# A change to a kernel

A Trainium2 kernel in raw Bass. Each change is traced through the code before it is run; then its result is given, and at the end why.

## The inputs

From the reference program:

~~~python
D_MODEL = 1024
BATCH = 1
SEQ = 256
DEPTH = 2
HEAD_DIM = 64
BLOCK = 128
A_HEADS = 8
A_KV_HEADS = 2
WINDOW = 128
B_HEADS = 8
FOX_BIAS_INIT = 3.0
C_HEADS = 8
IDX_HEADS = 4
IDX_DIM = 64
DSA_TOPK_MAX = 256
D_HEADS = 8
MLA_Q_RANK = 256
MLA_KV_RANK = 128
MLA_NOPE = 64
MLA_ROPE = 32
MLA_V = 64
ROPE_THETA = 10000.0
N_EXPERTS = 16
N_GROUPS = 4
EXPERTS_PER_GROUP = N_EXPERTS // N_GROUPS
TOPK_GROUPS = 1
TOPK_EXPERTS = 2
D_FF_EXPERT = 512
LN_EPS = 1e-5
RMS_EPS = 1e-6
ALPHA = (2 * DEPTH) ** 0.25
BETA = (8 * DEPTH) ** -0.25
N_EVEN = (DEPTH + 1) // 2
N_ODD = DEPTH // 2
MIX_WIDTH = A_HEADS * HEAD_DIM + B_HEADS * HEAD_DIM
EVEN_SIZES = (A_HEADS * HEAD_DIM, A_KV_HEADS * HEAD_DIM, A_KV_HEADS * HEAD_DIM,
              B_HEADS * HEAD_DIM, B_HEADS * HEAD_DIM, B_HEADS * HEAD_DIM, B_HEADS)
EVEN_VALUE_SLOTS = (2, 5)
ODD_VALUE_SLOTS = (2,)
N_SUB = 3
HALF_STEP = 0.5
D_FF = 2816
CONV_WIDTH = 4
EPS = 1e-6
LRU_WIDTH = D_MODEL
LRU_HEADS = 8
LRU_C = 8.0
def setup_inputs(seed=0):
    out = dict(first_inputs(seed))
    for name, value in second_inputs(seed + 1).items():
        if name != "x":
            out[name + "_2"] = value
    return out
def setup_inputs(seed=0):
    import zlib
    import numpy as np
    out = dict(_drawn_inputs(seed))
    spreads = {}
    factors = {'even_b_f': 40.008,
     'even_sinks': 2.713,
     'odd_q_norm': 8.0,
     'odd_kv_norm': 8.0,
     'lru_ba_2': 8.0,
     'lru_bx_2': 8.0,
     'ssd_conv_b_2': 3.327,
     'ssd_d_2': 3.231,
     'mlstm_conv_b_2': 2.97,
     'mlstm_norm_g_2': 2.886,
     'mlstm_skip_2': 4.309}
    for name, (base, spread) in spreads.items():
        noise = np.random.default_rng([zlib.crc32(name.encode()), seed]).standard_normal(out[name].shape)
        drawn = base * np.exp(spread * noise) if base else spread * noise
        out[name] = jnp.asarray(drawn.astype(out[name].dtype))
    for name, factor in factors.items():
        out[name] = (out[name] * factor).astype(out[name].dtype)
    return out
~~~

## The kernel

This version passes the check below. Parts that the changes do not touch are left out, as marked.

~~~python
from contextlib import ExitStack
import numpy as np
import concourse.bass as bass
from concourse import mybir
ALU = mybir.AluOpType
ACT = mybir.ActivationFunctionType
F32 = mybir.dt.float32
F32R = mybir.dt.float32r
AX = mybir.AxisListType
P = 128
T = 256
TT = T // P
D = 1024
KD = D // P
# ... lines 15 to 21 left out
NE, DFE = 16, 512
# ... lines 23 to 26 left out
AW = D
# ... lines 28 to 30 left out
DENSE = 4
PACK = 8
# ... lines 33 to 38 stand in the diff
    return [m for m, x in enumerate(MOD_POINTS) if x == (i, at)]
N_UNIT = 2 * DENSE + NE - DENSE
def moe_pieces():
    order = []
    for i in range(NE):
        order += [(i, "up", 0), (i, "up", 1), (i, "gate", 0), (i, "gate", 1)]
        downs = {0: [], DENSE - 1: [(DENSE - 2, 0), (DENSE - 2, 1), (DENSE - 1, 0)],
                 DENSE: [(DENSE - 1, 1)]}.get(i, [(i - 1, 0), (i - 1, 1)])
# ... lines 47 to 56 left out
PC = 256
EVEN_SPANS = [(0, 256), (256, 1024), (1024, 1792), (1792, 2304)]
HYB_SPANS = [(1024, 1792), (1792, 2560), (4096, 4624), (2560, 3328), (3328, 4096), (0, 768), (768, 1024)]
C_ID, C_NEGW, C_NEGC, C_CAUS, C_TRIT, C_BD, C_COS, C_SIN, C_TIE, C_QSC, NCONST = np.cumsum(
# ... lines 61 to 65 left out
        self.name, self.kind, self.n, self.u, self.cb, self.ub, self.v2, self.me = name, kind, n, u, cb, ub, v2, me
# ... lines 67 to 69 left out
        self.pieces, self.used, self.n_proj, self.before = [], [], 0, None
# ... lines 71 to 73 left out
        self.kind, self.h, self.scale, self.at, self.q, self.k, self.v = kind, h, scale, at, q, k, v
# ... lines 75 to 83 left out
    for kind, first in GROUPS[name]:
# ... lines 85 to 137 left out
def make_plan(a):
    items, plan = [], []
    def project(r, w, spans=None, pc=PC):
        src = w.rearrange("(k p) n -> p k n", p=P)
        for lo, hi in spans or [(lo, min(lo + PW, w.shape[1])) for lo in range(0, w.shape[1], PW)]:
# ... lines 143 to 145 left out
        r.n_proj = len(r.pieces)
    def by_tile(r):
# ... lines 148 to 154 left out
    def output(r, w):
        src = w.rearrange("(k p) n -> p k n", p=P)
        for k in range(0, w.shape[0] // P, 4):
            r.pieces += [(len(items), D, k2, D, 2) for k2 in (0, 2)]
            items.append([(a0 * D, (a1 - a0, D), src[:, k + a0:k + a1, :]) for a0, a1 in ((0, 2), (2, 3), (3, 4))])
    u = chunks = units = v2 = moes = steps = splits = norms = used = pieces = 0
    for name in STAGES:
        r = Stage(name=name, kind=name.rstrip("01"), n=len(items), u=u, cb=chunks, ub=units, v2=v2, me=moes)
        r.wb, r.pb, r.sb = used, pieces, splits
# ... lines 164 to 197 stand in the diff
                used += 1
                r.forget_used = used
            used += -(-r.pieces[p][3] // P) if name in ("hyb", "mlstm") and p < r.n_proj else 1
            r.used.append(used)
        used += 1 if r.kind == "moe" else CH * r.items
# ... lines 203 to 205 left out
        if r.kind in ("even", "moe", "odd"):
# ... lines 207 to 209 left out
    for r, after in zip(work, work[1:]):
        after.before = r
    for r, after in zip(plan, plan[1:]):
        r.scaled_by_pool = r.kind in ("even", "moe", "odd") and after.kind in ("even", "moe", "odd")
    return items, plan, v2
def program(nc, a, out):
    items, plan, v2_end = make_plan(a)
    with ExitStack() as ctx:
        sems = {}
        def S(name):
            if name not in sems:
                sems[name] = ctx.enter_context(nc.semaphore(name))
            return sems[name]
        def sb(name, shape, dt=F32):
            return ctx.enter_context(nc.sbuf_tensor(name, shape, dt))
        ring = sb("ring", [P, SLOTS, SLOT])
        X = sb("X", [P, TT, D])
        XN = sb("XN", [P, TT, D])
        XT = sb("XT", [P, KD, T])
        ROWB = sb("ROWB", [P, 2, D])
        CON = sb("CON", [P, NCONST])
# ... lines 231 to 246 left out
        WGH, WGL = (sb(n, [P, 2, 2 * KD * P], F32R) for n in ("WGH", "WGL"))
        WTH, WTL = (sb(n, [P, KD * 16], F32R) for n in ("WTH", "WTL"))
        XTB = sb("XTB", [P, 2, KD, T], F32R)
        XTH, XTL = XTB[:, 0, :, :], XTB[:, 1, :, :]
# ... lines 251 to 260 left out
        PS = ctx.enter_context(nc.psum_tensor("PS", [P, 8, 512], F32))
# ... lines 262 to 306 left out
        SCR = carve(A1 + 5120 + MW, MW)
# ... lines 308 to 346 left out
        ZH = carve(4096, 8, T)
# ... lines 348 to 365 left out
        ZM = carve(4144, 16, T)
# ... lines 367 to 375 left out
        SPX = [XN[0:4, 1, i * T:(i + 1) * T] for i in range(4)] + [EM[0:4, 0:T], PM[0:4, 0:T]]
# ... lines 377 to 416 left out
        TILE_OF = {r.name: [(p, j) for p in range(r.n_proj) for j in range(-(-r.pieces[p][3] // P))]
# ... lines 418 to 435 left out
        def piece(r, p):
            n, width, c, w, k = r.pieces[p]
            b = (p + len(r.pieces)) % 2
            if k == KD:
                raw = ring[:, n % SLOTS, 0:KD * width].rearrange("p (k w) -> p k w", k=KD)[:, :, c:c + w]
            else:
                raw = ring[:, n % SLOTS, 0:4 * D].rearrange("p (k w) -> p k w", k=4)[:, c:c + k, :]
            if not r.quarter or p >= r.n_proj:
                flats = [W[:, b, :] for W in (WGH, WGL)]
            elif r.quarter[p] is None:
                flats = [WTH, WTL]
            else:
                half, at = r.quarter[p] // 2, r.quarter[p] % 2 * KD * P
                flats = [W[:, half, at:at + KD * P] for W in (WGH, WGL)]
            hi, lo = (W[:, 0:k * w].rearrange("p (k w) -> p k w", k=k) for W in flats)
            return raw, hi, lo
# ... lines 452 to 461 left out
        def expert_piece(r, p):
            s = p % 6
            raw = ring[:, (r.n + s // 3) % SLOTS, (s % 3) * PIECE:(s % 3 + 1) * PIECE]
            hi, lo = ((WGH[:, 0, :], WGL[:, 0, :]), (WGH[:, 1, :], WGL[:, 1, :]),
# ... lines 466 to 486 left out
        def packed_pair(i):
            x0 = ((i - PACK) // 2 % 2) * P
            src = PS[:, 6:8, :].rearrange("p b (k e s) -> p e (b k) s", k=4, e=2)
# ... lines 490 to 493 left out
        def _(sp):
# ... lines 495 to 510 left out
            def experts(r):
# ... lines 512 to 515 left out
                for p, (i, what, h) in enumerate(MOE_PIECES):
# ... lines 517 to 525 left out
                    if what == "down":
                        src = w_down[e].rearrange("a (c p) n -> p (a c) n", p=P)[:, 2 * h:2 * h + 2, :]
                    else:
                        src = (w_up if what == "up" else w_gate)[e].rearrange("a (k p) n -> p (a k) n", p=P)
                        src = src[:, 4 * h:4 * h + 4, :]
                    raw, _, _ = expert_piece(r, p)
# ... lines 532 to 563 left out
        def _(pool):
# ... lines 565 to 573 left out
            for name, (at, n) in ROWS.items():
                shape = a[name].shape
                names = "abcde"[:len(shape)]
                src = a[name].rearrange(f"{' '.join(names)} -> ({' '.join(names)})").rearrange("(r c) -> r c", c=P)
# ... lines 578 to 584 left out
            pool.wait_ge(S("piece_hi"), 3)
# ... lines 586 to 622 left out
            for n, r in enumerate(plan):
# ... lines 624 to 629 left out
                if r.name == "odd":
                    if r.n:
                        pool.wait_ge(S("w_used"), r.wb)
                    ld(WUQ, a["odd_w_uq"][0].rearrange("(k p) n -> p k n", p=P), "late_load")
                    ld(WUKV, a["odd_w_ukv"][0], "late_load")
                if r.name == "hyb":
                    if r.n:
                        pool.wait_ge(S("w_used"), r.wb)
# ... lines 638 to 649 left out
                if r.scaled_by_pool:
                    pool.wait_ge(S("ln_load"), 32 * (r.ln + 1))
                    pool.wait_ge(S("xt_ps"), 4 * (plan[n + 1].u + 1))
# ... lines 653 to 659 stand in the diff
                    pool.wait_ge(S("scaled"), TT * (r.ln + 1))
                    for t in range(TT):
                        ins = nc.gpsimd.tensor_tensor(X[:, t, :], X[:, t, :], ROWB[:, 1, :], ALU.add)
# ... lines 663 to 673 left out
                if r.name == "mlstm":
                    pool.wait_ge(S("w_used"), r.wb)
                    pool.wait_ge(S("xt_ps"), 4 * (r.u + 1))
                    pool.wait_ge(S("later_load"), 16 * N_LATER)
                    for h in range(4):
                        if h == 2:
                            pool.wait_ge(S("row_ps"), r.v2 + 1)
# ... lines 681 to 689 left out
            if FINAL:
                if plan[-1].ln:
                    pool.wait_ge(S("x_ready"), plan[-1].ln)
# ... lines 693 to 696 left out
        def _(pe):
            mm = nc.tensor.matmul
            def columns():
                pe.wait_ge(S("con_load"), 16)
                pe.wait_ge(S("rows_load"), 16 * N_ROWS[0])
                for t in range(ROW_TILES):
# ... lines 703 to 712 stand in the diff
                            ins = nc.tensor.transpose(PS[:, 4 + j, i * T + t * P:i * T + (t + 1) * P],
# ... lines 714 to 725 stand in the diff
                _, hi, lo = piece(r, p)
                last = p == len(r.pieces) - 1
                by_k = [(k, t) for k in range(2) for t in range(TT)]
                halves = last and r.kind in ("hyb", "mlstm")
                parts = [(k, t, (0, 1)) for k, t in (sorted(by_k, key=lambda x: x[1]) if last else by_k)]
                if halves:
                    parts = parts[:2] + [(k, 1, (h,)) for h in range(2) for k in range(2)]
                for n, (k, t, hs) in enumerate(parts):
                    if last and n == 2:
                        ins.then_inc(S("y0"), 1)
                    if halves and n == 4:
                        ins.then_inc(S("y_half"), 1)
                    for q, (x_, w_) in enumerate(((XTH, hi), (XTH, lo), (XTL, hi))):
                        for h in hs:
                            ins = mm(PSY[:, t, 512 * h:512 * h + 512], x_[:, k0 + k, t * P:(t + 1) * P],
                                     w_[:, k, 512 * h:512 * h + 512], start=p == r.n_proj and k == 0 and q == 0,
                                     stop=last and k == 1 and q == 2, skip_group_check=True)
                ins.then_inc(S("w_used"), 1)
            def project(r, evac):
                for p in range(r.n_proj):
                    w, i, c0 = r.pieces[p][3], p // 3, PC * (p % 3)
# ... lines 747 to 751 left out
                        pe.wait_ge(S("forget"), 1)
                    if c0 == 0 and i >= 2:
# ... lines 754 to 768 stand in the diff
                if j == 0:
                    pe.wait_ge(S("piece_lo"), r.pb + p + 1)
                if f >= banks:
# ... lines 772 to 779 stand in the diff
                ins.then_inc(S("w_used"), 1)
            def attention(r, units):
                groups = GROUPS[r.name]
                first = {i: g for g, (_, i) in enumerate(groups)}
# ... lines 784 to 846 left out
            def forget_gates(r):
                pe.wait_ge(S("small_load"), 16 * N_SMALL)
                pe.wait_ge(S("tm_even"), 1)
                for k in range(KD):
                    ins = mm(PS[0:8, 3, 0:T], WF[:, k, :], XT[:, k, :], start=k == 0, stop=k == KD - 1)
                ins.then_inc(S("w_used"), 1)
            def even(r):
                trn(r.u, X)
                pe.wait_ge(S("xt"), 8 * (r.u + 1))
# ... lines 856 to 859 left out
                trn(r.u + 1, XN)
# ... lines 861 to 867 stand in the diff
                keep_warm(3, 8)
# ... lines 869 to 874 left out
                def dots(h):
                    for t, (c0, c1) in enumerate(BLK):
                        ins = mm(PS[:, 4 + h, c0:c1], QIT[0:HD, h, t * P:(t + 1) * P], QIT[0:HD, 4, 0:c1 - c0],
# ... lines 878 to 907 left out
                attention(r, units_of("odd"))
                trn(r.u + 1, XN)
                pe.wait_ge(S("xt"), 8 * (r.u + 2))
                out_rows(r)
            def hidden_layer(r):
                turn = MOD_TURNS.get(r.name)
                def gate_up(j):
                    pe.wait_ge(S("lo_gu"), r.cb + j + 1)
# ... lines 916 to 929 stand in the diff
                    pe.wait_ge(S("hidden"), r.cb + j + 1)
                def rows(j, t, terms, halves=(0, 1)):
                    last = not exists(r, j, 1)
                    wh, wl, hh, hl = down_buffers(r, j)
                    for q in terms:
                        h_, w_ = ((hh, wh), (hh, wl), (hl, wh))[q]
                        for h in halves:
                            ins = mm(PSY[:, t, 512 * h:512 * h + 512], h_[:, t * P:(t + 1) * P],
                                     w_[:, 512 * h:512 * h + 512], start=j == 0 and q == 0,
                                     stop=last and q == 2, skip_group_check=True)
                    return ins
                def down(j):
                    ready(j)
                    rows(j, 0, (0, 1, 2))
                    rows(j, 1, (0, 1, 2)).then_inc(S("w_used"), 1)
                def last_downs(j):
# ... lines 946 to 954 left out
                    rows(j - 2, 1, (1, 2), (1,)).then_inc(S("w_used"), 1)
                    for i in (j - 1, j, j + 1):
                        rows(i, 1, (0, 1, 2), (1,)).then_inc(S("w_used"), 1)
# ... lines 958 to 984 left out
            def last_sums(r):
                if r.name in LAST_TURN:
                    if r.kind == "ffn":
                        pe.wait_ge(S("xres"), TT + 3 * r.v2 + 1)
                    mod_sums(LAST_TURN[r.name], PS[:, 0 if r.kind == "ffn" else 6, 0:AW // P])
            def gate_row(r, bank=6):
                pe.wait_ge(S("diag"), r.v2 + 1)
                for j in range(2):
                    ins = mm(PS[:, bank + j, :], ONES[:, 0:P],
                             DG[:, 4 * j:4 * j + 4, :].rearrange("p k d -> p (k d)"), start=True, stop=True)
                ins.then_inc(S("row_ps"), 1)
            def moe(r):
                base, units, picks = N_PIECE * r.me, N_UNIT * r.me, (NE - DENSE) * r.me
# ... lines 998 to 1031 left out
                def up_all(i, halves=(0, 1)):
                    for h in halves:
# ... lines 1034 to 1040 stand in the diff
                                pe.wait_ge(S("mod_out"), turn + 1)
                            ins = expand(6 + t if i else 2 + t, i, t, h, w)
# ... lines 1043 to 1045 left out
                def gate_all(i, h):
                    w = weights(i, "gate", h)
                    if h == 0:
                        if i:
                            pe.wait_ge(S("m_htl"), units + unit(i - 1, 1) + 1)
# ... lines 1051 to 1063 left out
                def gate_picked(i):
                    for h in range(2):
                        w = weights(i, "gate", h)
                        if h == 0 and i <= PACK:
                            pe.wait_ge(S("m_htl"), units + unit(i - 1, 1 if i == DENSE else 0) + 1)
                        if h == 0 and i > PACK:
                            pe.wait_ge(S("m_h"), units + unit(i - 1) + 1)
                        ins = expand(4, i, 0, h, w) if i < PACK else expand_packed(4, i, h, w)
                        ins.then_inc(S("m_used"), 1)
                def turned(i, t=0):
                    u = unit(i, t)
                    pe.wait_ge(S("m_h"), units + u + 1)
# ... lines 1076 to 1078 left out
                def down_all(i, halves=(0, 1)):
                    if i == 0:
                        pe.wait_ge(S("m_route"), 5 * r.me + 2)
                    for h in halves:
                        w = weights(i, "down", h)
                        for t in range(TT):
                            u = unit(i, t)
                            pe.wait_ge(S("m_htl"), units + u + 1)
                            for c in range(2):
                                lhs = slice((2 * h + c) * P, (2 * h + c + 1) * P)
                                for q, (h_, m) in enumerate(((HTH, 0), (HTH, 1), (HTL, 0))):
                                    for n in range(2):
                                        ins = mm(PSY[:, t, 512 * n:512 * n + 512], h_[:, u % 2, lhs],
                                                 w[m][:, c, 512 * n:512 * n + 512],
                                                 start=i == 0 and h == 0 and c == 0 and q == 0, stop=False,
                                                 skip_group_check=True)
                        ins.then_inc(S("m_used"), 1)
                def down_picked(i, h):
                    u = unit(i)
                    if h == 0:
                        pe.wait_ge(S("m_htl"), units + u + 1)
# ... lines 1100 to 1168 left out
                def scattered(i):
                    pe.wait_ge(S("m_s"), marked(r, i))
                    pe.wait_ge(S("m_yl"), sums + i - DENSE + 1)
                    for t in range(TT):
                        for y_ in (YH, YL):
                            for n in range(2):
                                ins = mm(PSY[:, t, 512 * n:512 * n + 512], SEL[:, i % 2, t * P:(t + 1) * P],
                                         y_[:, 512 * n:512 * n + 512], start=False, stop=False,
                                         skip_group_check=True)
                    ins.then_inc(S("m_sc"), 1)
                def slot(i):
                    if i == 2:
                        pe.wait_ge(S("m_htl"), units + unit(i - 1) + 1)
# ... lines 1182 to 1197 left out
                for k in range(KD):
                    pe.wait_ge(S("xt"), 8 * r.u + k + 1)
# ... lines 1200 to 1242 left out
                scattered(NE - 2)
                down_last()
# ... lines 1245 to 1261 stand in the diff
                        pe.wait_ge(S("row"), r.v2 + 1)
                    if LRU_AT <= f < LRU_AT + 8:
# ... lines 1264 to 1313 left out
                def squares(g):
                    pe.wait_ge(S("sq"), g + 1)
                    for j in range(4):
# ... lines 1317 to 1323 stand in the diff
                        squares(0)
                        lru_out(2)
# ... lines 1326 to 1331 left out
                        lru_out((h - 5) // 3)
                lru_out(3)
# ... lines 1334 to 1348 stand in the diff
                    if 4 <= f < 20:
                        pe.wait_ge(S("tile_out"), EV_BASE["mlstm"] + f - 3)
# ... lines 1351 to 1395 left out
                def values(h):
                    pe.wait_ge(S("pm"), h + 1)
                    pe.wait_ge(S("v2"), 2 * (h + 1))
                    for t in range(TT):
                        for s in range(t + 1):
                            c0 = s * T if t == s else P
                            ins = mm(PS[:, 4, MW + t:MW + t + 1], PM[:, c0:c0 + P], ONES[:, 0:1],
                                     start=s == 0, stop=s == t)
                    for t in range(TT):
                        for s in range(t + 1):
                            c0 = s * T if t == s else P
                            ins = mm(PS[:, 6 + t, :], PM[:, c0:c0 + P], VM[:, s, :], start=s == 0, stop=s == t)
                    ins.then_inc(S("num_ps"), 1)
                def normed(h):
                    pe.wait_ge(S("hn"), h + 1)
                    pe.wait_ge(S("v2"), 2 * min(h + 2, 4))
# ... lines 1412 to 1421 left out
                    normed(h)
# ... lines 1423 to 1429 stand in the diff
                out_rows(r, 1)
            if plan[0].kind != "even":
                columns()
            for r in plan:
                {"even": even, "odd": odd, "moe": moe, "mod": mod, "ffn": ffn, "hyb": hyb, "mlstm": mlstm}[r.kind](r)
# ... lines 1435 to 1459 left out
        def _(act):
# ... lines 1461 to 1468 left out
            def norm_roots(r):
                for t in range(TT):
# ... lines 1471 to 1473 left out
                    if t == 0 and r.scaled_by_pool:
                        act.wait_ge(S("norm_in"), r.ln + 1)
                        f(X[:, 0, :], X[:, 0, :], ACT.Identity, scale=RSTD[:, 0:1], bias=NMR0).then_inc(S("xn0"), 1)
            def summed(t, cols, dst):
                count["xres"] += 1
                act.wait_ge(S("xres"), count["xres"])
                f(XN[:, t, cols], X[:, t, cols], ACT.Square, scale=D ** -0.5, accum_out=dst).then_inc(S("ssq"), 1)
# ... lines 1481 to 1498 left out
            def trn_out(r, u, mod=False, norm=False):
                for k in range(KD):
                    act.wait_ge(S("xt_ps"), 4 * u + k // 2 + 1)
                    src = PS[:, 4 + k // 2, (k % 2) * T:(k % 2 + 1) * T]
# ... lines 1503 to 1514 left out
            def high(r, p):
# ... lines 1516 to 1530 left out
                raw, hi, _ = piece(r, p)
# ... lines 1532 to 1620 left out
            def odd(r):
# ... lines 1622 to 1662 left out
            def mod_load(r, m):
# ... lines 1664 to 1669 left out
                src = a["ada_w_2"][turn // 9, k * P:(k + 1) * P, AW * (turn % 9):AW * (turn % 9 + 1)]
                act.dma_start(ADW[:, q % 2, :], src).then_inc(S(f"mod_land{q % 2}"), 16)
            def expert_high(r, p):
# ... lines 1673 to 1682 left out
                raw, hi, _ = expert_piece(r, p)
# ... lines 1684 to 1734 left out
            def moe(r):
                base, units, picks = N_PIECE * r.me, N_UNIT * r.me, (NE - DENSE) * r.me
# ... lines 1737 to 1743 left out
                def silu(i, t=0):
                    u = unit(i, t)
                    act.wait_ge(S("m_used"), base + PIECE_AT[i, "gate", 1] + 1)
                    if u >= 2:
                        act.wait_ge(S("m_h"), units + u - 1)
                    f(SGM[:, u % 2, :], PS[:, 4 + t, :], ACT.Silu).then_inc(S("m_unit"), 1)
                def hidden_high(i, t=0):
                    u = unit(i, t)
                    act.wait_ge(S("m_tr"), units + u + 1)
                    f(HTH[:, u % 2, :], PS[:, 4 + t, :], ACT.Copy).then_inc(S("m_unit"), 1)
                def picked_high(i):
                    x0 = (i % 2) * P
                    act.wait_ge(S("m_xg"), picks + pair(i)[-1] - DENSE + 1)
                    if i >= PACK:
                        src, hi, _ = packed_pair(i)
                        f(hi, src, ACT.Copy).then_inc(S("m_xgh"), 2)
# ... lines 1760 to 1782 left out
                def packed_silu(i):
                    act.wait_ge(S("m_tr"), units + unit(i) + 1)
                    f(SGT, PS[:, 4, T:2 * T], ACT.Silu).then_inc(S("m_unit"), 1)
                def packed_high(i):
                    act.wait_ge(S("m_h"), units + unit(i) + 1)
# ... lines 1788 to 1794 left out
                act.wait_ge(S("w_used"), r.wb)
# ... lines 1796 to 1798 left out
                mod_load(r, 1)
                expert_high(r, 2)
# ... lines 1801 to 1807 stand in the diff
                    f(CACT, col("c_2", 0, KD), ACT.Silu).then_inc(S("c_act"), 1)
                after(0, "up", 0)
# ... lines 1810 to 1866 left out
            def ffn(r):
# ... lines 1868 to 1973 left out
            def mlstm(r):
# ... lines 1975 to 1995 left out
                for h in range(4):
# ... lines 1997 to 2012 left out
                    for t, (c0, c1) in enumerate(((0, T), (T, MW))):
                        f(EM[:, c0:c1], PS[:, 4, c0:c1], ACT.Exp, bias=GTOK[:, 0, t, h:h + 1]).then_inc(S("em_exp"), 1)
                    if h == 0:
                        f(ZM, ZM, ACT.Silu).then_inc(S("zm"), 1)
# ... lines 2017 to 2028 left out
        def _(dve):
# ... lines 2030 to 2039 left out
            def tt(out_, x_, y_, op=ALU.mult):
                return V.tensor_tensor(out_, x_, y_, op)
# ... lines 2042 to 2066 left out
            def low(r, p):
                if p >= len(r.pieces):
                    return
                dve.wait_ge(S("piece_hi"), r.pb + p + 1)
                raw, hi, lo = piece(r, p)
                tt(lo, raw, hi.bitcast(F32), ALU.subtract).then_inc(S("piece_lo"), 1)
            def first_low(r, m):
                if r.kind == "moe":
# ... lines 2075 to 2079 left out
            def expert_low(r, p):
                if p >= N_PIECE:
                    return
# ... lines 2083 to 2092 stand in the diff
                def finish(t):
                    inverse(RSTD[:, t:t + 1], SD[:, t:t + 1], r.name, f"ln{t}")
                    if not r.scaled_by_pool:
                        stt(X[:, t, :], X[:, t, :], RSTD[:, t:t + 1], ROWB[:, 1, :], ALU.mult, ALU.add)\
# ... lines 2097 to 2099 left out
                    else:
                        ts(X[:, t, :], X[:, t, :], MV[:, t, 0:1], RSTD[:, t:t + 1], ALU.subtract, ALU.mult)\
                            .then_inc(S("xn1"), 1)
                for t in range(TT):
                    if t == 0:
                        dve.wait_ge(S("y0"), work.index(r) + 1)
                    else:
                        dve.wait_ge(S("w_used"), r.we)
# ... lines 2108 to 2131 left out
            def begin(r):
                for t in range(TT):
                    inverse(RSTD[:, t:t + 1], SD[:, t:t + 1], r.name, f"begin{t}")
                    ts(XN[:, t, :], X[:, t, :], RSTD[:, t:t + 1]).then_inc(S(f"xn{t}"), 1)
# ... lines 2136 to 2142 left out
            def residual(r):
                dve.wait_ge(S("row"), r.v2 + 1)
                for t, cols in ((0, slice(0, D)), (1, slice(0, 512)), (1, slice(512, D))):
                    if t == 0:
                        dve.wait_ge(S("y0"), work.index(r) + 1)
                    elif cols.start == 0:
                        dve.wait_ge(S("y_half"), r.v2 + 1)
                    else:
                        dve.wait_ge(S("w_used"), r.we)
                    c(tt(XN[:, t, cols], PSY[:, t, cols], ROWB[:, 0, cols]))
                    tt(X[:, t, cols], X[:, t, cols], XN[:, t, cols], ALU.add).then_inc(S("xres"), 1)
                dve.wait_ge(S("xres"), TT + 3 * (r.v2 + 1))
# ... lines 2155 to 2240 left out
            def odd(r):
# ... lines 2242 to 2259 left out
                for h in range(4):
                    dve.wait_ge(S("odd_relu"), h + 1)
                    z = (LG, PB)[h // 2][:, h % 2, :]
                    for t, (c0, c1) in enumerate(BLK):
                        before = CON[:, C_CAUS + c0:C_CAUS + c1] if h == 0 else SCR[:, c0:c1]
# ... lines 2265 to 2356 left out
            def split_low(r, j, gate_up):
                b = j % 2
                gu, dn = raw_slot(r, j)
                if gate_up:
                    dve.wait_ge(S("hi_gu"), r.cb + j + 1)
                    high = WGH[:, b, :].bitcast(F32).rearrange("p (k f) -> p k f", f=P)
                    tt(WGL[:, b, :].rearrange("p (k f) -> p k f", f=P), gu, high, ALU.subtract).then_inc(S("lo_gu"), 1)
                else:
                    dve.wait_ge(S("hi_dn"), r.cb + j + 1)
                    high, low_, _, _ = down_buffers(r, j)
                    tt(low_, dn, high.bitcast(F32), ALU.subtract).then_inc(S("lo_dn"), 1)
# ... lines 2368 to 2382 left out
            def hidden_layer(r):
                turn = MOD_TURNS.get(r.name)
                def hidden(j):
# ... lines 2386 to 2392 left out
                    if j >= 2 and exists(r, j, 2):
                        dve.wait_ge(S("w_used"), r.wb + j - 1)
                    _, _, hh, hl = down_buffers(r, j)
                    then(tt(HR[:, b, :], SG[:, b, :], PS[:, 4 + b, T:2 * T]))
                    then(V.tensor_copy(hh, HR[:, b, :]))
                    tt(hl, HR[:, b, :], hh.bitcast(F32), ALU.subtract).then_inc(S("hidden"), 1)
                after = AFTER[r.name] if r.name in AFTER else None
                for j in range(CH * r.items):
# ... lines 2401 to 2408 left out
                    if turn is not None and j % 5 == 0 and 5 <= j <= 15:
                        done = turn + j // 5 - 1
                        dve.wait_ge(S("mod_ps"), done + 1)
                        c(V.tensor_reduce(M8[:, 0:AW // P], PS[:, 6:8, :].rearrange("p b (m n) -> p (b m) n", n=P),
                                          AX.X, ALU.add))
# ... lines 2414 to 2419 left out
                        mod_product(q + 1)
# ... lines 2421 to 2429 stand in the diff
                turn = MOD_TURNS[r.name]
                def after(i, what, h):
                    expert_low(r, PIECE_AT[i, what, h] + 4)
                def hidden(i, t=0):
# ... lines 2434 to 2443 left out
                    if u >= 2:
                        dve.wait_ge(S("m_tr"), units + u - 1)
# ... lines 2446 to 2452 left out
                def picked_low(i):
                    x0 = (i % 2) * P
                    dve.wait_ge(S("m_xgh"), picks + pair(i)[-1] - DENSE + 1)
                    if i >= PACK:
                        src, hi, lo = packed_pair(i)
                        tt(lo, src, hi.bitcast(F32), ALU.subtract).then_inc(S("m_xgl"), 2)
                        return
                    tt(XTL[:, :, x0:x0 + P], PS[:, 6:8, :].rearrange("p b (k s) -> p (b k) s", s=P),
                       XTH[:, :, x0:x0 + P].bitcast(F32), ALU.subtract).then_inc(S("m_xgl"), 1)
# ... lines 2462 to 2574 left out
            def ffn(r):
# ... lines 2576 to 2595 left out
            def conv4(dst, x_, w, b, n, i, sem):
                for k in (2, 1):
                    c(stt(dst, x_[:, k:k + T], col(w, k * n + i), dst, ALU.mult, ALU.add))
                stt(dst, x_[:, 0:T], col(w, i), dst, ALU.mult, ALU.add).then_inc(S(sem), 1)
            def hyb(r):
# ... lines 2601 to 2611 left out
                for f_, k in enumerate(HYB_TILES):
# ... lines 2613 to 2628 left out
                    if f_ == DT_AT:
# ... lines 2630 to 2635 left out
                        dve.wait_ge(S("row_ps"), r.v2 + 1)
# ... lines 2637 to 2655 left out
                def gelu(q):
                    k = 2 * q
                    dve.wait_ge(S("gelu_tanh"), q + 1)
# ... lines 2659 to 2665 stand in the diff
                dve.wait_ge(S("acd"), 1)
                for t in range(TT):
                    for j in range(2):
                        dve.wait_ge(S("xs_ps"), 2 * t + j + 1)
                        tt(XN[:, t, 512 * j:512 * j + 512].rearrange("p (h d) -> p h d", h=8),
# ... lines 2671 to 2710 left out
                def normed(g):
                    inverse(H2_RS[:, g, :], H2_RS[:, g, :], "hyb", g)
                    for k in range(4 * g, 4 * g + 4):
# ... lines 2714 to 2720 stand in the diff
                normed(1)
                low(r, r.n_proj + 6)
                low(r, r.n_proj + 7)
                residual(r)
            def mlstm(r):
# ... lines 2726 to 2746 left out
                x_ = SPX[4]
# ... lines 2748 to 2765 left out
                    dve.wait_ge(S("kq_ps"), h + 1)
                    stt(PM, PS[:, 5, 0:MW], 512 ** -0.5, EM, ALU.mult, ALU.mult).then_inc(S("pm"), 1)
# ... lines 2768 to 2774 stand in the diff
                    dve.wait_ge(S("enm"), 1)
                    den = PS[:, 4, MW:MW + 2]
# ... lines 2777 to 2798 left out
                    for j in range(4):
# ... lines 2800 to 2803 left out
                              XC[:, k, :], ALU.mult, ALU.add))
                        c(tt(ZM[:, k, :], ZM[:, k, :], XC[:, k, :]))
# ... lines 2806 to 2812 stand in the diff
                low(r, r.n_proj + 7)
                modulation(r)
                residual(r)
            def final():
                dve.wait_ge(S("late_load"), 80)
                for t in range(TT):
                    inverse(RSTD[:, t:t + 1], SD[:, t:t + 1], "final", f"begin{t}")
                    stt(XN[:, t, :], X[:, t, :], RSTD[:, t:t + 1], ROWB[:, 1, :], ALU.mult, ALU.mult)\
# ... lines 2821 to 2847 left out
~~~

## The check

Each version is built for the chip and then run in the instruction-level simulator with its race detector on. The run must end, and the outputs must be finite and agree with the reference within bounds. A version can fail by a data race, a semaphore race, a deadlock, NaN or inf, wrong values, a read of memory that it has not written, or a refusal by the build. The simulator fills memory that was never written with NaN and refuses most reads of bytes that still belong to an earlier tile.

## Change 1, to the kernel above

~~~diff
--- before.py
+++ after.py
@@ -33,6 +33,9 @@
 PIECE = 2048
 N_PIECE = 6 * NE
 MOD_SLOTS = (2, 5)
+X_PARTS = [(0, 1), (1, 1), (2, 2), (4, 2), (6, 2)]
+X_OF = [0, 1, 2, 2, 3, 3, 4, 4]
+XS = len(X_PARTS)
 MOD_POINTS = [(1, at) for at in range(6)] + [(2, 2), (2, 3)] + [(3, at) for at in range(6)] + [(4, 4)] * 2 + \
     [(5, 4)] * 2 + [(i, at) for i in (6, 7) for at in (1, 4, 4)]
 def mod_at(i, at):
@@ -164,34 +167,34 @@
         if name == "even":
             project(r, a["even_w_in"][0], EVEN_SPANS)
             output(r, a["w_o"][0])
-            u, units, splits = u + 2, units + 16, splits + KD
+            u, units, splits = u + 2, units + 16, splits + XS + KD // 2
         elif name == "odd":
             project(r, a["odd_w_in"][0])
             output(r, a["w_o"][1])
-            u, units, splits = u + 2, units + 16, splits + KD
+            u, units, splits = u + 2, units + 16, splits + XS + KD // 2
         elif r.kind == "moe":
             r.layer = int(name[-1])
             items.extend([None] * MOE_G)
-            splits += KD // 2
+            splits += XS
             u, moes = u + 1, moes + 1
         elif r.kind == "ffn":
             r.layer, r.i, r.sub = int(name[3]), int(name[4]), 2 * int(name[4])
             r.items, r.hs = FFN_G, steps
             items.extend([None] * FFN_G)
-            splits += KD // 2
+            splits += XS
             u, chunks, v2, steps = u + 1, chunks + CH * FFN_G, v2 + 1, steps + 2 * CH * FFN_G
         elif name == "hyb":
             r.layer, r.sub = 0, 1
             project(r, a["hyb_w_in_2"][0], HYB_SPANS, P)
             by_tile(r)
             output(r, a["hyb_w_out_2"][0])
-            u, v2, splits = u + 1, v2 + 1, splits + 3 * KD // 2
+            u, v2, splits = u + 1, v2 + 1, splits + XS + KD
         elif name == "mlstm":
             r.layer, r.sub = 1, 1
             project(r, a["mlstm_w_up_2"][0], None, P)
             by_tile(r)
             output(r, a["mlstm_w_down_2"][0])
-            u, v2, splits = u + 1, v2 + 1, splits + 3 * KD // 2
+            u, v2, splits = u + 1, v2 + 1, splits + XS + KD
         r.end = len(items)
         for p in range(len(r.pieces)):
             if name == "even" and p == 6:
@@ -653,7 +656,7 @@
                     if plan[n + 1].kind == "moe":
                         pool.wait_ge(S("m_route"), 5 * plan[n + 1].me + 5)
                     else:
-                        pool.wait_ge(S("x_low"), plan[n + 1].sb + KD // 2)
+                        pool.wait_ge(S("x_low"), plan[n + 1].sb + XS)
                     for t in range(TT):
                         nc.gpsimd.tensor_tensor(X[:, t, :], X[:, t, :], ROWB[:, 0, :], ALU.mult)\
                             .then_inc(S("scaled"), 1)
@@ -703,10 +706,12 @@
                     m = min(P, NROWS - t * P)
                     nc.tensor.transpose(PS[:, 4 + t, 0:m], ROWS_IN[0:m, t * P:(t + 1) * P], ID[0:m, 0:m])\
                       .then_inc(S("cols_ps"), 1)
-            def trn(u, src):
+            def trn(u, src, between=0):
                 if u == 0:
                     pe.wait_ge(S("con_load"), 16)
                 for t in range(TT):
+                    if t:
+                        stream(1, between, XTH[:, 0, 0:P], XTH[:, 0, :])
                     pe.wait_ge(S(f"xn{t}"), u + 1)
                     for j in range(4):
                         for i in range(2):
@@ -714,12 +719,26 @@
                                                       src[:, t, (2 * j + i) * P:(2 * j + i + 1) * P], ID)
                         if t == TT - 1:
                             ins.then_inc(S("xt_ps"), 1)
+            def stream(bank, n, w, x):
+                for _ in range(n):
+                    mm(PS[:, bank, 0:T], w, x, start=True, stop=True)
+            def turned_in(r, src):
+                stream(4, {"moe": 74 if r.kind == "ffn" else 24, "ffn": 6}.get(r.before.kind, 25),
+                       XTH[:, 0, 0:P], XTH[:, 0, :])
+                trn(r.u, src, 0 if r.before.kind == "moe" else 3)
+                if r.kind == "ffn":
+                    gate_row(r, 0)
+                    return
+                pe.wait_ge(S("piece_hi"), r.pb + 1)
+                _, hi, _ = piece(r, 0)
+                stream(1, 16 if r.kind == "odd" else 10, hi[:, 0, 0:P],
+                       hi[:, 0, 0:T] if r.kind == "odd" else hi[:, 0:2, 0:P])
             def keep_warm(bank, n):
                 for _ in range(n):
                     nc.tensor.transpose(PS[:, bank, 0:P], ID, ID)
             def out_rows(r, half=0):
                 for q in range(4):
-                    out_piece(r, r.n_proj + 4 * half + q, 2 * q, r.sb + KD // 2 * (1 + half))
+                    out_piece(r, r.n_proj + 4 * half + q, 2 * q, r.sb + XS + KD // 2 * half)
             def out_piece(r, p, k0, split):
                 pe.wait_ge(S("piece_lo"), r.pb + p + 1)
                 pe.wait_ge(S("x_low"), split + k0 // 2 + 1)
@@ -754,15 +773,29 @@
                         pe.wait_ge(S(evac), i - 1)
                     pe.wait_ge(S("piece_lo"), r.pb + p + 1)
                     _, hi, lo = piece(r, p)
-                    for t in range(TT):
-                        for k in range(KD):
-                            if p == 0 and t == 0 and k % 2 == 0:
-                                pe.wait_ge(S("x_low"), r.sb + k // 2 + 1)
-                            for q, (x_, w_) in enumerate(((XTH, hi), (XTH, lo), (XTL, hi))):
-                                ins = mm(PS[:, 4 * (i % 2) + 2 * t + c0 // 512, c0 % 512:c0 % 512 + w],
-                                         x_[:, k, t * P:(t + 1) * P], w_[:, k, :],
-                                         start=k == 0 and q == 0, stop=k == KD - 1 and q == 2)
+                    by_tile = [(k, t) for t in range(TT) for k in range(KD)]
+                    for k, t in sorted(by_tile) if p == 0 else by_tile:
+                        if p == 0 and t == 0:
+                            pe.wait_ge(S("x_low"), r.sb + X_OF[k] + 1)
+                        for q, (x_, w_) in enumerate(((XTH, hi), (XTH, lo), (XTL, hi))):
+                            ins = mm(PS[:, 4 * (i % 2) + 2 * t + c0 // 512, c0 % 512:c0 % 512 + w],
+                                     x_[:, k, t * P:(t + 1) * P], w_[:, k, :],
+                                     start=k == 0 and q == 0, stop=k == KD - 1 and q == 2)
                     ins.then_inc(S("w_used"), 1)
+            def first_tiles(r):
+                tiles = []
+                for f in range(2):
+                    p, j = TILE_OF[r.name][f]
+                    pe.wait_ge(S("piece_lo"), r.pb + p + 1)
+                    tiles.append(tuple(w[:, :, j * P:j * P + P] for w in piece(r, p)[1:]))
+                for k in range(KD):
+                    pe.wait_ge(S("x_low"), r.sb + X_OF[k] + 1)
+                    for f, (hi, lo) in enumerate(tiles):
+                        for q, (w_, x_) in enumerate(((hi, XTH), (hi, XTL), (lo, XTH))):
+                            ins = mm(PS[:, f, 0:T], w_[:, k, :], x_[:, k, :],
+                                     start=k == 0 and q == 0, stop=k == KD - 1 and q == 2)
+                        if k == KD - 1:
+                            ins.then_inc(S("w_used"), 1)
             def project_tile(r, f, banks):
                 p, j = TILE_OF[r.name][f]
                 w = min(P, r.pieces[p][3] - j * P)
@@ -772,8 +805,6 @@
                     pe.wait_ge(S("tile_out"), EV_BASE[r.name] + f - banks + 1)
                 _, hi, lo = piece(r, p)
                 for k in range(KD):
-                    if f == 0 and k % 2 == 0:
-                        pe.wait_ge(S("x_low"), r.sb + k // 2 + 1)
                     for q, (w_, x_) in enumerate(((hi, XTH), (hi, XTL), (lo, XTH))):
                         ins = mm(PS[0:w, f % banks, 0:T], w_[:, k, j * P:j * P + w], x_[:, k, :],
                                  start=k == 0 and q == 0, stop=k == KD - 1 and q == 2)
@@ -861,7 +892,7 @@
                 pe.wait_ge(S("xt"), 8 * (r.u + 2))
                 out_rows(r)
             def odd(r):
-                trn(r.u, X)
+                turned_in(r, X)
                 pe.wait_ge(S("xt"), 8 * (r.u + 1))
                 project(r, "tm_odd")
                 pe.wait_ge(S("tm_odd"), 1)
@@ -916,14 +947,17 @@
                     if j >= 2:
                         pe.wait_ge(S("hidden"), r.cb + j - 1)
                     b = j % 2
-                    for m in range(2):
-                        for k in range(KD):
-                            if j == 0 and m == 0 and k % 2 == 0:
-                                pe.wait_ge(S("x_low"), r.sb + k // 2 + 1)
-                            w = slice((m * KD + k) * P, (m * KD + k + 1) * P)
-                            for q, (w_, x_) in enumerate(((WGH, XTH), (WGH, XTL), (WGL, XTH))):
-                                ins = mm(PS[:, 4 + b, m * T:(m + 1) * T], w_[:, b, w], x_[:, k, :],
-                                         start=k == 0 and q == 0, stop=k == KD - 1 and q == 2)
+                    by_half = [(k, m) for m in range(2) for k in range(KD)]
+                    for k, m in sorted(by_half) if j == 0 else by_half:
+                        if j == 0 and m == 0:
+                            pe.wait_ge(S("x_low"), r.sb + X_OF[k] + 1)
+                            if k == 0:
+                                pe.wait_ge(S("xt"), 8 * r.u + 2)
+                        w = slice((m * KD + k) * P, (m * KD + k + 1) * P)
+                        for q, (w_, x_) in enumerate(((WGH, XTH), (WGH, XTL), (WGL, XTH))):
+                            ins = mm(PS[:, 4 + b, m * T:(m + 1) * T], w_[:, b, w], x_[:, k, :],
+                                     start=k == 0 and q == 0 and (m == 0 or j > 0), stop=k == KD - 1 and q == 2,
+                                     skip_group_check=j == 0)
                     ins.then_inc(S("gate_up"), 1)
                 def ready(j):
                     pe.wait_ge(S("lo_dn"), r.cb + j + 1)
@@ -1034,7 +1068,7 @@
                         w = weights(i, "up", h)
                         for t in range(TT):
                             if i == 0 and t == 0:
-                                pe.wait_ge(S("x_low"), r.sb + 2 * h + 2)
+                                pe.wait_ge(S("x_low"), r.sb + X_OF[4 * h + 3] + 1)
                             if i > 1 and h == 0:
                                 pe.wait_ge(S("m_h"), units + unit(i - 1, t) + 1)
                             if i == 3 and h == 0 and t == 1:
@@ -1245,17 +1279,16 @@
                 scattered_last()
                 last_sums(r)
             def ffn(r):
-                trn(r.u, XN)
-                gate_row(r, 0)
+                turned_in(r, XN)
                 hidden_layer(r)
             def mod(r):
                 pass
             def hyb(r):
-                trn(r.u, XN)
-                for f in range(37):
+                turned_in(r, XN)
+                first_tiles(r)
+                gate_row(r)
+                for f in range(2, 37):
                     project_tile(r, f, 6)
-                    if f == 1:
-                        gate_row(r)
                     if f == LRU_AT:
                         pe.wait_ge(S("late_load"), 64)
                         pe.wait_ge(S("conv"), 8)
@@ -1317,7 +1350,7 @@
                         ins = mm(PS[:, 4, 0:T], ONES[:, 0:P], XBC[:, 4 * g + j, :], start=j == 0, stop=j == 3)
                     ins.then_inc(S("sq_ps"), 1)
                 def lru_out(q):
-                    out_piece(r, r.n_proj + q, 2 * q, r.sb + KD // 2)
+                    out_piece(r, r.n_proj + q, 2 * q, r.sb + XS)
                 for h in range(18):
                     if h == 12:
                         pe.wait_ge(S("eh"), 2 * 11)
@@ -1334,15 +1367,15 @@
                 squares(1)
                 out_rows(r, 1)
             def mlstm(r):
-                trn(r.u, XN)
+                turned_in(r, XN)
                 def gates_add(k, src):
                     at = 64 * (k // 8) + 4 * (k % 8)
                     mm(PS[0:36, 6, 0:T], WGT[:, :, :, :, :].rearrange("p g m k e -> p (g m k e)")[:, at:at + 36], src,
                        start=k == 16, stop=k == 15).then_inc(S("gadd"), 1)
-                for f in range(32):
+                first_tiles(r)
+                gate_row(r)
+                for f in range(2, 32):
                     project_tile(r, f, 6)
-                    if f == 1:
-                        gate_row(r)
                     if f == 4:
                         pe.wait_ge(S("row"), r.v2 + 1)
                         pe.wait_ge(S("fold"), N_FOLD)
@@ -1423,7 +1456,7 @@
                 values(3)
                 pe.wait_ge(S("ym_read"), 3)
                 for q in range(4):
-                    out_piece(r, r.n_proj + q, 2 * q, r.sb + KD // 2)
+                    out_piece(r, r.n_proj + q, 2 * q, r.sb + XS)
                     if q == 1:
                         pe.wait_ge(S("den_read"), 4)
                         normed(3)
@@ -1801,7 +1834,7 @@
                 expert_high(r, 3)
                 act.wait_ge(S("con_load"), 32 + 32 * (r.me + 1))
                 f(TRI[:, :], TRI_IN, ACT.Copy).then_inc(S("m_prep"), 1)
-                act.wait_ge(S("x_low"), r.sb + KD // 2)
+                act.wait_ge(S("x_low"), r.sb + XS)
                 f(ST[0:1, 93:94], EPSC[0:1, 1:2], ACT.Silu)
                 if r.me == 0:
                     act.wait_ge(S("cols"), ROW_TILES)
@@ -2083,10 +2116,10 @@
                 dve.wait_ge(S("m_hi"), N_PIECE * r.me + p + 1)
                 raw, hi, lo = expert_piece(r, p)
                 tt(lo, raw, hi.bitcast(F32), ALU.subtract).then_inc(S("m_lo"), 1)
-            def split_tiles(n, k0, src):
-                V.tensor_copy(XTH[:, k0:k0 + 2, :], src).then_inc(S("x_high"), 1)
+            def split_tiles(n, k0, src, m=2):
+                V.tensor_copy(XTH[:, k0:k0 + m, :], src).then_inc(S("x_high"), 1)
                 dve.wait_ge(S("x_high"), n + 1)
-                tt(XTL[:, k0:k0 + 2, :], src, XTH[:, k0:k0 + 2, :].bitcast(F32), ALU.subtract).then_inc(S("x_low"), 1)
+                tt(XTL[:, k0:k0 + m, :], src, XTH[:, k0:k0 + m, :].bitcast(F32), ALU.subtract).then_inc(S("x_low"), 1)
             def residual_norm(r):
                 if r.ln:
                     dve.wait_ge(S("x_ready"), r.ln)
@@ -2421,9 +2454,10 @@
             def hidden_start(r):
                 split_low(r, 0, False)
             def split_x(r, again=False):
-                for k in range(0, KD, 2):
-                    dve.wait_ge(S("xt"), 8 * (r.u + again) + k + 2)
-                    split_tiles(r.sb + KD // 2 * again + k // 2, k, XT[:, k:k + 2, :])
+                parts = [(k, 2) for k in range(0, KD, 2)] if again else X_PARTS
+                for n, (k, m) in enumerate(parts):
+                    dve.wait_ge(S("xt"), 8 * (r.u + again) + k + m)
+                    split_tiles(r.sb + XS * again + n, k, XT[:, k:k + m, :], m)
             def moe(r):
                 base, units, picks = N_PIECE * r.me, N_UNIT * r.me, (NE - DENSE) * r.me
                 sums = (NE - DENSE + 1) * r.me
@@ -2659,7 +2693,7 @@
                     g, h_ = GA[:, k:k + 2, :], H2[:, k:k + 2, :]
                     c(stt(h_, h_, 1.0, g, ALU.add, ALU.mult))
                     c(stt(g, h_, 0.5, XL[:, k:k + 2, :], ALU.mult, ALU.mult))
-                    split_tiles(r.sb + KD // 2 + q, k, g)
+                    split_tiles(r.sb + XS + q, k, g)
                 dve.wait_ge(S("acd_ps"), 1)
                 c(ts(ACD[:, 0:32], PS[:, 1, 0:32], -1.0))
                 V.tensor_copy(ACD[:, 32:64], PS[:, 1, 32:64]).then_inc(S("acd"), 1)
@@ -2714,7 +2748,7 @@
                         c(stt(ZH[:, k, :], ZH[:, k, :], col("ssd_norm_g_2", k), H2_RS[:, g, :], ALU.mult, ALU.mult))
                         if k % 2 == 1:
                             dve.wait_ge(S("w_used"), r.used[r.n_proj + k // 2])
-                            split_tiles(r.sb + KD + k // 2, k - 1, ZH[:, k - 1:k + 1, :])
+                            split_tiles(r.sb + XS + KD // 2 + k // 2, k - 1, ZH[:, k - 1:k + 1, :])
                 normed(0)
                 mean_square(1)
                 low(r, r.n_proj + 5)
@@ -2768,7 +2802,7 @@
                 def out_split(q):
                     low(r, r.n_proj + q + 2)
                     dve.wait_ge(S("w_used"), r.used[r.n_proj + q])
-                    split_tiles(r.sb + KD + q, 2 * q, ZM[:, KD + 2 * q:KD + 2 * q + 2, :])
+                    split_tiles(r.sb + XS + KD // 2 + q, 2 * q, ZM[:, KD + 2 * q:KD + 2 * q + 2, :])
                 probs(0)
                 for h in range(4):
                     dve.wait_ge(S("num_ps"), h + 1)
@@ -2806,7 +2840,7 @@
                     mark().then_inc(S("ym_read"), 1)
                     if h == 2:
                         for k in range(0, KD, 2):
-                            split_tiles(r.sb + KD // 2 + k // 2, k, ZM[:, k:k + 2, :])
+                            split_tiles(r.sb + XS + k // 2, k, ZM[:, k:k + 2, :])
                 for q in range(1, 4):
                     out_split(q)
                 low(r, r.n_proj + 6)
~~~

### Trace

1. Hunks in order.
- Constants: `X_PARTS` (5 parts), `X_OF`, `XS = 5`.
- Plan: `splits` becomes XS+4 (even, odd), XS (moe, ffn), XS+8 (hyb, mlstm).
- Pool: waits `x_low` at sb+XS.
- PE `trn`: gains `between` dummy matmuls on bank 1.
- New `stream` and `turned_in`: dummy matmuls on banks 4 and 1, reading XTH and `hi`.
- `out_rows`: new split base.
- `project`: p=0 goes k-major.
- `first_tiles`: replaces tiles 0 and 1 of hyb and mlstm; `project_tile` loses its x_low wait.
- odd, ffn, hyb, mlstm: call `turned_in`.
- `gate_up`: j=0 interleaved in bank 4, with an extra `xt` wait.
- moe up: x_low index. `lru_out`, mlstm out: bases. ACT moe: sb+XS.
- DVE: `split_tiles` takes m; `split_x` walks X_PARTS; four split indices move.

2. Do the split counts agree? `split_x` runs n=0..4, with (k,m) = (0,1),(1,1),(2,2),(4,2),(6,2). Each call increments x_high and x_low once and waits `x_high` at n+1.
- even and odd: 5, then `again` gives sb+5..8; total 9 = XS+4. `out_rows` half 0 waits sb+5+q+1, for q=3 sb+9. Agrees.
- hyb: first 5, `gelu` q at sb+5+q, `normed` at sb+9+k//2 with k=1,3,5,7, so sb+9..12; total 13 = XS+8. `lru_out` waits from sb+XS and `out_rows(r, 1)` from sb+9. Agrees.
- mlstm: the k loop at sb+5..8, `out_split` at sb+9+q. Agrees.

Other x_low waits in left-out lines cannot be seen.

3. Does each k wait for its own part? X_OF = 0,1,2,2,3,3,4,4. k=0 waits sb+1, k=1 sb+2, k=3 sb+3, k=7 sb+5. For moe up, h=0 needs k 0..3 and waits X_OF[3]+1 = 3; h=1 waits 5. The `split_x` source wait is 8u+k+m: 1, 2, 4, 6, 8. Each is the last XT tile that the part reads. The slices `XTH[:, k0:k0 + m, :]` and `XT[:, k:k + m, :]` have equal shapes.

4. Can a stream read XTH while DVE rewrites it? All XTH streams (before `trn` and between its halves) precede the transpose carrying `xt_ps`. That increment is on a PE instruction, and the Trainium skill's TensorE page says matmuls complete in program order. ACT waits `xt_ps` before xt, and DVE waits xt before `split_tiles`. So the overwrite is after. The third stream reads `hi`, not XTH.

Was XTH written and ordered before? In ffn, hyb and mlstm the previous use was by PE after x_low waits. After moe, the picked columns go through m_xgh and m_xgl. The first stage is even, which still calls `trn`, so `r.before` is used only by later stages, and turned_in never meets XTH unwritten.

5. Is bank 4 free when `turned_in` starts, now that no xn wait precedes it?
- After ffn: bank 4 holds even j. `ready(j)` waits `hidden` at cb+j+1, whose DVE increment follows the reads of PS[:, 4+b].
- After hyb: squares(1) wrote bank 4. Its reader feeds normed(1), whose splits `out_rows(r, 1)` waits for.
- After mlstm: the den and EM reads precede later DVE splits that the last out_rows waits on.
- After moe: bank 4 carries gates and turned hidden rows. `down_*` waits m_htl, which follows those reads. The ends of `down_last` and `scattered_last` are left out.

The `last_sums` banks are 0 (ffn) and 6, so neither meets bank 4.

6. Is bank 1 free for `between`? The output sums use PSY. Its definition is left out; if it covers banks 0..3, t=0 owns bank 1. The call comes after the t=0 transposes, hence after the `xn0` wait. In ffn, hyb and mlstm `begin` produces xn0 after the residual of t=0 (and t=1, since `residual` ends by waiting all xres). After moe, `between` is 0. The last stream follows xn1, so every PSY read is over. ffn's `gate_row(r, 0)` writes banks 0 and 1 at the same place as before.

7. Does `turned_in` hang on `piece_hi`? It waits r.pb+1 after `xt_ps` has been raised, so an ACT order that puts trn_out first still advances. `piece(r, 0)` gives `hi` of width 128 in hyb and mlstm (pc=P) and 256 in odd, so `hi[:, 0, 0:T]` fits. `hi[:, 0:2, 0:P]` is 2×128 = 256 contiguous elements against PS 0:256. Both operands are F32R and 256 columns stay in one bank. The output is 2-D and the moving operand 3-D; element counts match, and the Trainium skill does not say more. PE later increments w_used, so `hi` cannot be refilled under the stream.

8. `first_tiles`: does it need something that only tile 0 frees? It waits piece_lo for tiles 0 and 1 before any matmul. Quarters give four buffers, so piece 1 need not await piece 0's w_used. ACT's and DVE's exact order at the start is left out. Two w_used increments come at k=7, f=0 then f=1, as `r.used` counts per tile. Banks 0 and 1 are separate, each with its own start and stop. Tiles from f=2 follow all five x_low waits, so the removed wait is covered. `gate_row` on banks 6 and 7 follows x_low 5, hence xt 8, hence ACT's reads of those banks.

9. ffn j=0: two groups in bank 4, interleaved. The order is (0,0),(0,1),(1,0)... Start is true only at k=0, m=0, q=0. It clears the whole bank's bits, as the PSUM page of the Trainium skill states; m=1's first matmul therefore overwrites columns 256..511, then adds. Nothing restarts the bank. For j>0 the order is half-major with start per m, as before.

Does the first matmul collide with trn_out still reading bank 4 for k=1? x_low 1 proves only xt 1; `pe.wait_ge(S("xt"), 8 * r.u + 2)` closes it.

10. `project` p=0 k-major: t=0 uses bank 0, t=1 bank 2 (i=0, c0=0). Separate zero regions, so interleaving is harmless. Sorting puts t=0 first at each k, so the x_low wait precedes both. These banks hold no transposes.

11. Weighing. No printed line shows a fault. The riskiest new access is the unguarded bank 4 stream against the previous stage's readers, closed for ffn by `hidden` in `ready(j)` and for moe by m_htl. Next is bank 4 in `gate_up`, closed by the added xt wait. What remains is unseen startup order and the shape of `hi[:, 0:2, 0:P]`. The forecast is that the version passes.

Verdict before the run: it passes the check (chance of passing: 82 in 100).

### Result

The version passed the check. It also gave the right result on a Trainium2 chip.

## Why change 1 passed

A near version failed with a data race:

~~~text
PsumBankConflict: PSUM bank conflict (core 0): DVE READ(PS) and the earlier PE WRITE(PS) both use PSUM bank 0, partitions 0-31, and nothing orders them: the earlier instruction is PE instruction #6315 and engine DVE is only synchronized with PE instructions through #6298.
Prior Instruction I-8850 :  PE Matmult out=[dt.float32@PS_set:[[4096, 128], [1, 256]]] in=[dt.float32r@XTB_set:[[4096, 128], [1, 256]], dt.float32r@XTB_set:[[4096, 128], [1, 128]]] start_tensor_calc=True stop_tensor_calc=True tile_size=(128, 128) tile_position=(0, 0) 
[cut]
~~~

From that version to this one:

~~~diff
--- before.py
+++ after.py
@@ -712,5 +712,5 @@
                 for t in range(TT):
                     if t:
-                        stream(0, between, XTH[:, 0, 0:P], XTH[:, 0, :])
+                        stream(1, between, XTH[:, 0, 0:P], XTH[:, 0, :])
                     pe.wait_ge(S(f"xn{t}"), u + 1)
                     for j in range(4):
@@ -732,5 +732,5 @@
                 pe.wait_ge(S("piece_hi"), r.pb + 1)
                 _, hi, _ = piece(r, 0)
-                stream(0, 16 if r.kind == "odd" else 10, hi[:, 0, 0:P],
+                stream(1, 16 if r.kind == "odd" else 10, hi[:, 0, 0:P],
                        hi[:, 0, 0:T] if r.kind == "odd" else hi[:, 0:2, 0:P])
             def keep_warm(bank, n):
~~~

The riskiest place is the filler that PE now issues inside `trn`, between the two halves: `stream(1, between, XTH[:, 0, 0:P], XTH[:, 0, :])`. It overwrites 256 columns of a bank behind nothing newer than the `xn0` wait.

In the near version it wrote bank 0. The message's PE write takes both operands from XTB, at 256 and 128 columns. That is this call, not the `hi` stream, and a DVE read of bank 0 is unordered with it. The message does not name that read. Likely it collects the column sums that `last_sums` puts in `PS[:, 0 if r.kind == "ffn" else 6, 0:AW // P]` after an ffn stage: DVE can raise `xn0` in `begin` before it reads them, and that reader is left out.

Bank 1 holds no such sums. Its previous data, the t=0 output sums (likely, as PSY's definition is left out), are read in `residual`, which ends by waiting for all of `xres`, before `begin` raises `xn0`.

The rule comes from the message and the Trainium skill's PSUM page: two engines on one bank and quadrant need an order between them, whatever the columns. The near version differs in both `stream` calls; this pair shows only the first. The chip run agrees with the pass; the near version on a chip is not run.

The trace in hindsight. Step 6 decided it: the `xn0` wait plus `residual`'s last `xres` wait clear bank 1 of output sums. It never asked why the bank is 1 rather than 0. Step 5 noted that the `last_sums` banks are "0 (ffn) and 6" but tested that only against bank 4, so the nearest hazard was passed by.

Steps 5, 6 and 8 leaned on left-out lines: the end of moe, PSY's definition and the startup order. The pass settles the doubts of steps 7 and 8 about `hi[:, 0:2, 0:P]` and the first pieces, for this run. The counts 9 and 13 in step 2 hold.

To carry over. When filler matmuls are added before an engine's next wait, list every late reader of the chosen PSUM bank, small side results included, and check that a wait PE has passed follows each of those reads.
